# A change to a kernel

A Trainium2 kernel in Tile. Each change is traced through the code before it is run; then its result is given, and at the end why.

## The inputs

From the reference program:

~~~python
D_MODEL = 1024
BATCH = 1
SEQ = 1024
DEPTH = 1
DEC_BATCH = 8
DEC_SEQ = 4
PAST_LEN = 1024
PAGE_SIZE = 128
CHUNK = 128
A_GROUPS = 4
A_GROUP_DIM = 128
A_WIDTH = A_GROUPS * A_GROUP_DIM
HEAD_DIM = 64
KV_HEADS = 4
DIL_PAIRS = ((128, 1), (512, 4), (2048, 16))
N_DIL = len(DIL_PAIRS)
Q_HEADS = N_DIL * KV_HEADS
Q_W = Q_HEADS * HEAD_DIM
KV_W = KV_HEADS * HEAD_DIM
BAND = 128
MAX_WINDOW = 2048
C_WIDTH = 512
CONV_W = 3
D_FF = -(-(8 * D_MODEL) // (3 * 256)) * 256
EPS = 1e-6
SPLIT_SIZES = (A_WIDTH, A_WIDTH, Q_W, KV_W, KV_W, C_WIDTH, C_WIDTH, C_WIDTH, D_MODEL, D_MODEL, D_MODEL)
SPLIT_IDX = tuple(sum(SPLIT_SIZES[:i + 1]) for i in range(len(SPLIT_SIZES) - 1))
IN_W = sum(SPLIT_SIZES)
kernel_name = 'hybrid_gated_gmlp_dilated_conv_decoder_step'
_drawn_inputs = setup_inputs
def setup_inputs(seed: int = 0) -> dict:
    key = jax.random.key(seed)
    ks = jax.random.split(key, 24)
    f32 = jnp.float32
    def nrm(i, shape, scale):
        return jax.random.normal(ks[i], shape, f32) * scale
    win = min(MAX_WINDOW, PAST_LEN)
    return {
        'x_prompt': nrm(0, (BATCH, SEQ, D_MODEL), 1.0),
        'x_sample': nrm(1, (DEC_BATCH, DEC_SEQ, D_MODEL), 1.0),
        'cache_k_win': nrm(2, (DEPTH, DEC_BATCH, win, KV_HEADS, HEAD_DIM), 1.0),
        'cache_v_win': nrm(3, (DEPTH, DEC_BATCH, win, KV_HEADS, HEAD_DIM), 1.0),
        'state_conv': nrm(4, (DEPTH, DEC_BATCH, CONV_W - 1, C_WIDTH), 1.0),
        'g_pre_mix': 1.0 + nrm(5, (DEPTH, D_MODEL), 0.02),
        'g_post_mix': 1.0 + nrm(6, (DEPTH, D_MODEL), 0.02),
        'g_pre_ffn': 1.0 + nrm(7, (DEPTH, D_MODEL), 0.02),
        'g_post_ffn': 1.0 + nrm(8, (DEPTH, D_MODEL), 0.02),
        'w_in': nrm(9, (DEPTH, D_MODEL, IN_W), D_MODEL ** -0.5),
        'a_ln_g': 1.0 + nrm(10, (DEPTH, A_WIDTH), 0.02),
        'a_ln_b': nrm(11, (DEPTH, A_WIDTH), 0.02),
        'a_ws': nrm(12, (DEPTH, A_GROUPS, CHUNK, CHUNK), CHUNK ** -0.5),
        'a_bs': 1.0 + nrm(13, (DEPTH, A_GROUPS, CHUNK), 0.02),
        'c_conv_w': nrm(14, (DEPTH, CONV_W, C_WIDTH), CONV_W ** -0.5),
        'c_conv_b': nrm(15, (DEPTH, C_WIDTH), 0.02),
        'w_br_a': nrm(16, (DEPTH, A_WIDTH, D_MODEL), A_WIDTH ** -0.5),
        'w_br_b': nrm(17, (DEPTH, KV_W, D_MODEL), KV_W ** -0.5),
        'w_br_c': nrm(18, (DEPTH, C_WIDTH, D_MODEL), C_WIDTH ** -0.5),
        'b_gate': nrm(19, (DEPTH, 3 * D_MODEL), 0.02),
        'w_o': nrm(20, (DEPTH, D_MODEL, D_MODEL), D_MODEL ** -0.5),
        'w_ff_gate': nrm(21, (DEPTH, D_MODEL, D_FF), D_MODEL ** -0.5),
        'w_ff_up': nrm(22, (DEPTH, D_MODEL, D_FF), D_MODEL ** -0.5),
        'w_ff_down': nrm(23, (DEPTH, D_FF, D_MODEL), D_FF ** -0.5),
    }
def setup_inputs(seed=0):
    import zlib
    import numpy as np
    out = dict(_drawn_inputs(seed))
    spreads = {}
    factors = {'g_post_mix': 3.324,
     'g_pre_ffn': 3.443,
     'g_post_ffn': 56.138,
     'a_ln_g': 19.941,
     'a_ln_b': 20.26,
     'a_bs': 6.192,
     'c_conv_b': 4.378,
     'b_gate': 8.0}
    for name, (base, spread) in spreads.items():
        noise = np.random.default_rng([zlib.crc32(name.encode()), seed]).standard_normal(out[name].shape)
        drawn = base * np.exp(spread * noise) if base else spread * noise
        out[name] = jnp.asarray(drawn.astype(out[name].dtype))
    for name, factor in factors.items():
        out[name] = (out[name] * factor).astype(out[name].dtype)
    return out
~~~

## The kernel

This version passes the check below. Parts that the changes do not touch are left out, as marked.

~~~python
from contextlib import ExitStack, nullcontext
from itertools import chain
import concourse.bass as bass
import concourse.tile as tile
from concourse import mybir
from concourse._compat import with_exitstack
F32 = mybir.dt.float32
F32R = mybir.dt.float32r
AF = mybir.ActivationFunctionType
ALU = mybir.AluOpType
AX = mybir.AxisListType
P = 128
D = 1024
KD = D // P
TP = 1024
TS = 32
T = TP + TS
NB = 3
BW = T // NB
PB = (BW, BW, TP - 2 * BW)
LW = BW
QW = T // 4
QP = 288
H = 64
NKV = 4
AW = 512
FF = 2816
NF = FF // P
DIL = (1, 4, 16)
EPS = 1e-6
NEG = -1.0e30
REFETCH = 4
NKS = 672
SLOPES = [[2.0 ** (-8.0 * (g * NKV + h + 1) / 12.0) * DIL[g] for h in range(NKV)] for g in range(3)]
U_K, U_UA, U_Q, U_C, U_G = 0, 2, 6, 12, 24
U_BA, U_BC, U_BB = 48, 52, 56
U_O, U_FF = 58, 66
N_UNITS = U_FF + 2 * NF
NP = NF // 2
NC = (NP + 1) // 2
def _unit_order():
    n = [(u, False) for u in range(U_G)]
    n[U_UA + 1] = (U_UA + 1, True)
    n += [(u, False) for u in (U_G, U_G + 1, )]
    n += [(U_BA, False), (U_BB, False), (U_BA + 1, False), (U_BA + 2, False), (U_BB + 1, False), (U_BA + 3, False)]
    n += [(u, False) for u in range(U_BC, U_BC + 4)]
    n += [(U_O + f, f >= REFETCH) for f in range(KD)]
    n += [(U_O + f, False) for f in range(REFETCH)] * 3
    return n
@with_exitstack
def tile_decoder_step(ctx: ExitStack, tc: tile.TileContext, i, o):
    nc = tc.nc
    SB, PS = bass.MemoryType.SB, bass.MemoryType.PSUM
    cp = ctx.enter_context(tc.tile_pool(name="cp", bufs=1))
    up = ctx.enter_context(tc.tile_pool(name="up", bufs=32))
    wp = ctx.enter_context(tc.tile_pool(name="wp", bufs=3))
    sp = ctx.enter_context(tc.tile_pool(name="sp", bufs=2))
    front = ExitStack()
    vp = front.enter_context(tc.tile_pool(name="vp", bufs=3))
    banked = ExitStack()
    pp = banked.enter_context(tc.tile_pool(name="pp", bufs=2, space=PS))
    dp = ctx.enter_context(tc.tile_pool(name="dp", bufs=1, space=bass.MemoryType.DRAM))
    serial = [0]
    def nm(s):
        serial[0] += 1
        return f"{s}_{serial[0]}"
    def U(dt=F32, w=T):
        return up.tile([P, w], dt, tag="U", name=nm("U"))
    def V(dt=F32):
        return vp.tile([P, T], dt, tag="V", name=nm("V"))
    banks = {"mm": 2, "s": 4, "t": 1, "o": 1}
    turn = [0]
    def psum(tag=None):
        if tag is None:
            turn[0] += 1
            tag = ("mm", "s", "s")[turn[0] % 3]
        return pp.tile([P, 512], F32, tag=tag, name=nm(tag), bufs=banks[tag])
    def norm_bank():
        return psum("t")
    def const(name, shape, src=None, dt=F32):
        t = cp.tile(shape, dt, tag=name, name=name)
        if src is not None:
            fill(t, src)
        return t
    def small(shape, tag, bufs=2, dt=F32):
        return sp.tile(shape, dt, tag=tag, name=nm(tag), bufs=bufs)
    def tmp(tag="ta"):
        return small([P, 2 * QW], tag, 3)
    def claim(*tiles):
        for t in tiles:
            nc.gpsimd.memset(t[:, :1].bitcast(F32), 0.0)
    def split(x, hi, lo, eng=None):
        nc.scalar.copy(hi, x)
        (eng or nc.vector).tensor_tensor(out=lo, in0=x, in1=hi.bitcast(F32), op=ALU.subtract)
    as_written = [False]
    def matmul(*a, **k):
        ins = nc.tensor.matmul(*a, **k)
        return tc.keep_in_program_order(ins) if as_written[0] else ins
    def mm3(out, w, x, start, stop, onto=False):
        matmul(out, w[0], x[0], start=start, stop=False, skip_group_check=onto)
        matmul(out, w[0], x[1], start=False, stop=False, skip_group_check=onto)
        matmul(out, w[1], x[0], start=False, stop=stop, skip_group_check=onto)
    order = _unit_order()
    ready, fetched, pace = [], [0], [None]
    def load(n):
        raw = wp.tile([P, 1024], F32, tag="wr", name=nm("wr"), bufs=3)
        pace[0] = nc.sync.dma_start(out=raw, in_=i["w"][n])
        return raw
    def fill(out, in_):
        with tc.issue_after(pace[0].ins):
            nc.sync.dma_start(out=out, in_=in_)
    def fetch(n, spare=False, raw=None):
        raw = raw or load(n)
        if spare:
            kept = U_O <= n < U_O + REFETCH + 2
            hi, lo = (V(F32R) if kept else U(F32R))[:, :1024], (V(F32R) if n == U_O + REFETCH else U(F32R))[:, :1024]
        else:
            hi = wp.tile([P, 1024], F32R, tag="wh", name=nm("wh"), bufs=3)
            lo = wp.tile([P, 1024], F32R, tag="wl", name=nm("wl"), bufs=3)
        split(raw, hi, lo)
        return hi, lo
    def ahead(n):
        while len(ready) < n and fetched[0] < len(order):
            m, spare = order[fetched[0]]
            ready.append((m, fetch(m, spare)))
            fetched[0] += 1
    def unit(n, more=1):
        ahead(1 + more)
        m, halves = ready.pop(0)
        assert m == n, (m, n)
        return halves
    def bs(b):
        return slice(b * BW, (b + 1) * BW)
# ... lines 134 to 137 left out
    last = nc.scalar.activation(small([P, 12], "r4")[:, :4], ones[:, :4], AF.Square)
    def rstd(*sums, out=None, soon=True):
        w = sums[0].shape[-1]
        n = w // 32
        ps = norm_bank()
        with tc.high_priority() if soon else nullcontext():
            for q, s in enumerate(sums):
                matmul(ps[:, :w], ones, s, start=q == 0, stop=q == len(sums) - 1)
        t = tmp("tb")[:, :w]
        nc.vector.transpose(t, ps[:, :w])
        r = small([P, 12], "r4")[:, :n]
# ... lines 149 to 158 left out
    G_PM, G_QM, G_PF, G_QF, V_BG, V_CW, V_CB = 0, 8, 16, 24, 32, 56, 68
    def vec(off):
        return vecs[:, off : off + 1]
    h_hi = [U(F32R) for _ in range(KD)]
    h_lo = [U(F32R) for _ in range(KD)]
    def load_blk(src, parts=1, ts=None):
        ts = ts or [U() for _ in range(3)]
        for q in range(3):
            n = min(3, KD - 3 * q)
            step = n if parts == 1 else 1
            for c in range(0, n, step):
                nc.sync.dma_start(
                    out=ts[q][:, c * BW : (c + step) * BW], in_=src[:, 3 * q + c : 3 * q + c + step, :]
                )
        return ts
    def blk(ts, k):
        return ts[k // 3][:, (k % 3) * BW : (k % 3 + 1) * BW]
    def first_sums(xt):
        sums = []
        for q in range(2):
            ssum = small([P, LW], "ssum", 3)[:, :BW]
            for k in range(4 * q, 4 * q + 4):
                sq = ssum if k % 4 == 0 else tmp()[:, :BW]
                nc.scalar.activation(sq, blk(xt, k), AF.Square)
                if k % 4:
                    nc.vector.tensor_add(ssum, ssum, sq)
            sums.append(ssum)
        return sums
    def proj(w, b, ps):
        for k in range(KD):
            c = slice(k * P, (k + 1) * P)
            mm3(
                ps[:, :BW],
                (w[0][:, c], w[1][:, c]),
                (h_hi[k][:, bs(b)], h_lo[k][:, bs(b)]),
                k == 0,
                k == KD - 1,
            )
# ... lines 197 to 199 left out
    after = [last.ins]
    def then(f, *args):
        with tc.issue_after(after[0]):
            return f(*args)
    def scale_in(xt, k0, k1):
        for k in range(k0, k1):
            x, hi, lo = blk(xt, k), h_hi[k][:, bs(0)], h_lo[k][:, bs(0)]
            with tc.issue_after(after[0]):
                last = nc.scalar.activation(hi, x, AF.Copy, scale=vec(G_PM + k))
            after[0] = last.ins
            nc.vector.scalar_tensor_tensor(
                out=lo, in0=x, scalar=vec(G_PM + k), in1=hi.bitcast(F32), op0=ALU.mult, op1=ALU.subtract
            )
    def rows_norm(b, xt):
        rstd(*then(first_sums, xt), out=rb[:, bs(b)], soon=False)
    h_dram = dp.tile([P, KD, T], F32, tag="h_dram", name="h_dram")
    def normed(b, xt):
        for k in range(KD):
            x = blk(xt, k)
            nc.vector.scalar_tensor_tensor(
                out=x, in0=x, scalar=vec(G_PM + k), in1=rb[:, bs(b)], op0=ALU.mult, op1=ALU.mult
            )
            split(x, h_hi[k][:, bs(b)], h_lo[k][:, bs(b)])
# ... lines 223 to 230 left out
    raw = [wp.tile([P, 1024], F32, tag="wr", name=nm("wr"), bufs=3)]
# ... lines 232 to 237 left out
    w4 = [[wp.tile([P, 1024], F32R, tag=t, name=nm(t), bufs=3) for t in ("wh", "wl")]]
# ... lines 239 to 247 left out
    for b in range(NB):
        pss = [psum() for _ in range(4)]
        for f in range(2):
            proj(w4[f], b, pss[f])
# ... lines 252 to 258 left out
        for f in range(4):
            dst, ps = (kT[f] if f < 2 else uT[f - 2])[:, bs(b)], pss[f][:, :BW]
            if b == 0:
                nc.vector.tensor_tensor(out=dst, in0=ps, in1=rb[:, bs(0)], op=ALU.mult)
                ps = dst
            elif f < 2:
# ... lines 265 to 270 left out
    HV = (AW + 256) // 2
    def wv_half(c):
        wv = []
        for k2 in range(KD // 2):
            raw = wp.tile([P, 1024], F32, tag="wr", name=nm("wr"), bufs=3)
            nc.sync.dma_start(out=raw[:, : 2 * HV], in_=i["wv"][c, k2])
            hi, lo = U(F32R), U(F32R)
            split(raw[:, : 2 * HV], hi[:, : 2 * HV], lo[:, : 2 * HV])
            for q in range(2):
                wv.append((hi[:, q * HV : (q + 1) * HV], lo[:, q * HV : (q + 1) * HV]))
        return wv
    hs = wp.tile([P, 1024], F32R, tag="wh", name=nm("wh"), bufs=3)
# ... lines 283 to 289 left out
    v_dram = dp.tile([TP, 256], F32, tag="v_dram", name="v_dram")
    v_smp = const("v_smp", [TS, 256])
    gv = [U(F32, 1024) for _ in range(5)]
    def gvt(n):
        return gv[n // 2][:, (n % 2) * AW : (n % 2 + 1) * AW]
    mv = const("mv", [P, 9, 2])
    nc.vector.memset(mv, 1.0)
    def va_stats(n, rows):
        st = small([P, 6], "bst")
        nc.vector.bn_stats(out=st[:rows], in_=gvt(n)[:rows])
        nc.vector.bn_aggr(out=mv[:rows, n, :], in_=st[:rows])
# ... lines 301 to 356 left out
        fill=0.0,
# ... lines 358 to 365 left out
        fill=0.0,
# ... lines 367 to 389 left out
    outs = dp.tile([10, P, T], F32, tag="outs", name="outs")
# ... lines 391 to 404 left out
        ps = psum("s")
# ... lines 406 to 415 left out
    st_dram = dp.tile([TP, 3, 8], F32, tag="st_dram", name="st_dram")
    oT = [[None, None] for _ in range(3)]
    def regroup(dst, ps, g, b):
        d, n0, n = DIL[g], b * BW, PB[b]
        nc.vector.tensor_scalar(
            out=dst[:, :TP].rearrange("p (c a) -> p c a", c=d)[:, :, n0 // d : (n0 + n) // d],
            in0=ps[:, :n].rearrange("p (a c) -> p c a", c=d),
            scalar1=H ** -0.5,
            scalar2=None,
            op0=ALU.mult,
        )
# ... lines 427 to 446 left out
    for g in range(3):
# ... lines 448 to 475 left out
        for hp in range(2):
# ... lines 477 to 503 left out
            for n in range(8):
# ... lines 505 to 508 left out
                if n % 2 == 0:
                    pss = [psum("s"), psum("s")]
                pt = tmp()[:, :512].rearrange("p (h k) -> p h k", h=2)
                nmax = small([P, 2], "nmax", 4)
                for h in range(2):
                    hs_ = slice(h * 64, (h + 1) * 64)
                    ps = pss[h][:, (n % 2) * 256 : (n % 2) * 256 + nk * P]
                    nc.tensor.matmul(
                        ps,
                        qT[hs_, n * P : (n + 1) * P],
                        kg[hp][hs_, k0 : k0 + nk * P],
                        start=True,
                        stop=True,
                    )
                    nc.vector.tensor_tensor_reduce(
# ... lines 524 to 527 left out
                        scalar=-3.0e38,
                        op0=ALU.add,
                        op1=ALU.max,
                        accum_out=stg[:, n, hp * 2 + h : hp * 2 + h + 1],
                    )
                nc.vector.tensor_scalar(
                    out=nmax, in0=stg[:, n, hp * 2 : hp * 2 + 2], scalar1=-1.0, scalar2=None, op0=ALU.mult
                )
                for h in range(2):
# ... lines 537 to 543 left out
                    )
                tp = psum("t")
                for h in range(2):
                    for c in range(nk):
                        at = (h * nk + c) * P
                        last = nc.tensor.transpose(tp[:, at : at + P], pt[:, h, c * P : (c + 1) * P], ident)
                pT = tmp("tb")
                nc.vector.tensor_copy(pT[:, : 2 * nk * P], tp[:, : 2 * nk * P])
                late.append((n, nk, pT))
                if n % 2 and n > 1:
                    with tc.issue_after(last.ins):
                        for _ in range(2):
# ... lines 556 to 574 left out
    def sample_set(se):
        hp, bg = se // 2, se % 2
        msk = U()
        fill(msk[:, :NKS], i["maskS"][se])
        kv = [U() for _ in range(5)]
        for q in range(5):
            fill(kv[q][:, :1024], i["kv"][hp, bg, q])
        if se == 0:
            fill(hmask, i["hmask"])
        for _ in range(3):
            yield
        pa, pb = psum("s"), psum("s")
        rows = [slice(32 * j, 32 * j + 32) for j in range(4)]
        qb = [qs[:, hp, bg * 4 + j, :] for j in range(4)]
        for j, r in enumerate(rows):
            nc.tensor.matmul(
                pa[r, :512], qb[j], kv[j // 2][:, (j % 2) * 512 : (j % 2 + 1) * 512], start=True, stop=True
            )
        for j, r in enumerate(rows):
            nc.tensor.matmul(pb[r, :P], qb[j], kv[2][:, j * P : (j + 1) * P], start=True, stop=True)
        for j, r in enumerate(rows):
            nc.tensor.matmul(pb[r, P : P + TS], qb[j], kS[:, hp, :], start=True, stop=True)
        s = msk
        m0 = small([P, 1], "m0")
        m = stS[:, 0, se : se + 1]
        nc.vector.tensor_tensor_reduce(
            out=s[:, :512], in0=pa, in1=msk[:, :512], scale=1.0, scalar=-3.0e38,
            op0=ALU.add, op1=ALU.max, accum_out=m0,
        )
        nc.vector.tensor_tensor_reduce(
            out=s[:, 512:NKS], in0=pb[:, :160], in1=msk[:, 512:NKS], scale=1.0, scalar=m0,
            op0=ALU.add, op1=ALU.max, accum_out=m,
        )
        nm_ = small([P, 1], "nms")
        nc.vector.tensor_scalar(out=nm_, in0=m, scalar1=-1.0, scalar2=None, op0=ALU.mult)
        nc.scalar.activation(
            s[:, :NKS], s[:, :NKS], AF.Exp, bias=nm_, accum_out=stS[:, 1, se : se + 1]
        )
        yield
        pT = U()
        tp = psum("t")
        for c in range(4):
            nc.tensor.transpose(tp[:, c * P : (c + 1) * P], s[:, c * P : (c + 1) * P], ident)
        nc.vector.tensor_copy(pT[:, :512], tp)
        tp = psum("t")
        nc.tensor.transpose(tp[:, :P], s[:, 512:640], ident)
        nc.tensor.transpose(tp[:TS, P : 2 * P], s[:, 640:NKS], ident)
        nc.vector.tensor_copy(pT[:, 512:640], tp[:, :P])
        nc.vector.tensor_copy(pT[:TS, 640:768], tp[:TS, P : 2 * P])
        yield
        po = psum("o")
        for c in range(5):
            for j, r in enumerate(rows):
                m = j * 5 + c + 4
                vc = kv[2 + m // 8][:, (m % 8) * P : (m % 8 + 1) * P]
                nc.tensor.matmul(
                    po[r, :P], pT[:, c * P + 32 * j : c * P + 32 * j + 32], vc,
                    start=c == 0, stop=False,
                )
        for j, r in enumerate(rows):
            nc.tensor.matmul(
                po[r, :P], pT[:TS, 640 + 32 * j : 640 + 32 * j + 32], v_smp[:, hp * P : (hp + 1) * P],
                start=False, stop=True,
            )
        nc.scalar.copy(oS[:, se, :], po[:, :P])
        yield
    def branch_in(o0, nk, xs):
        ts = [U() for _ in range(nk)]
        for k, t in enumerate(ts):
            fill(t, outs[o0 + k])
        for t in ts:
            yield
            xs.append((U(F32R), U(F32R)))
            split(t, *xs[-1])
    def mix_groups():
# ... lines 650 to 666 left out
        for g in range(3):
            dst = den if g == 0 else dtmp
            nc.vector.tensor_tensor(out=dst, in0=rw[:, :, g * 4 : g * 4 + 4], in1=dn[g], op=ALU.mult)
            if g:
                nc.vector.tensor_add(den, den, dtmp)
        nc.vector.reciprocal(den, den)
        for g in range(3):
            s = rw[:, :, g * 4 : g * 4 + 4]
            nc.vector.tensor_tensor(out=s, in0=s, in1=den, op=ALU.mult)
        yield
        yield
        rT = U(F32R, TP)[:12], U(F32R, TP)[:12]
        for half in range(2):
            tp = psum("t")
            for n in range(4):
                nc.tensor.transpose(tp[:12, n * P : (n + 1) * P], rw[:, half * 4 + n, :], ident)
# ... lines 683 to 686 left out
        for hp in range(2):
            for g in range(3):
                for half in range(2):
                    ps = psum("s")
                    for q in range(2):
                        nc.tensor.matmul(
# ... lines 693 to 703 left out
                    if g == 0:
                        nc.vector.tensor_tensor(out=dst, in0=ps, in1=oT[0][hp][:, half * 512 : (half + 1) * 512], op=ALU.mult)
                    else:
                        t5 = tmp("tb")[:, :512]
                        nc.vector.tensor_tensor(
                            out=t5.rearrange("p (a c) -> p a c", c=d), in0=psv, in1=src, op=ALU.mult
                        )
                        nc.vector.tensor_add(dst, dst, t5)
                yield
            nc.scalar.dma_start(out=outs[4 + hp][:, :TP], in_=ob[hp][:, :TP])
    def sample_sum():
        tp = psum("t")
        nc.tensor.transpose(tp[:4, :P], stS[:, 0, :], ident)
        nc.tensor.transpose(tp[:4, P : 2 * P], stS[:, 1, :], ident)
        sT = tmp()[:4, : 2 * P]
        nc.vector.tensor_copy(sT, tp[:4, : 2 * P])
        mv4 = sT[:, :P].rearrange("p (j g x) -> p j g x", j=4, x=8)
# ... lines 721 to 724 left out
        nc.vector.tensor_tensor(out=mxs, in0=mxs, in1=mv4[:, :, 2, :], op=ALU.max)
        ws = tmp()[:4, :P]
        nc.vector.memset(ws, 0.0)
        wv4 = ws.rearrange("p (j g x) -> p j g x", j=4, x=8)
        for g in range(3):
            nc.vector.tensor_tensor(out=wv4[:, :, g, :], in0=mv4[:, :, g, :], in1=mxs, op=ALU.subtract)
        nc.scalar.activation(ws, ws, AF.Exp)
        dsum = small([4, 4, 8], "dsum", 1)
        dt2 = small([4, 4, 8], "dt2", 1)
        for g in range(3):
            dst = dsum if g == 0 else dt2
            nc.vector.tensor_tensor(out=dst, in0=wv4[:, :, g, :], in1=dv4[:, :, g, :], op=ALU.mult)
            if g:
                nc.vector.tensor_add(dsum, dsum, dt2)
        nc.vector.reciprocal(dsum, dsum)
        for g in range(3):
            nc.vector.tensor_tensor(out=wv4[:, :, g, :], in0=wv4[:, :, g, :], in1=dsum, op=ALU.mult)
        yield
        tp = psum("t")
        nc.tensor.transpose(tp[:, :4], ws, ident[:4, :4])
        rS = small([P, 4], "rS", 1)
        nc.vector.tensor_copy(rS, tp[:, :4])
        for hp in range(2):
            yield
            ps = psum("t")
            for bg in range(2):
                se = hp * 2 + bg
                nc.vector.scalar_tensor_tensor(
                    out=oS[:, se, :], in0=oS[:, se, :], scalar=rS[:, se : se + 1], in1=hmask, op0=ALU.mult, op1=ALU.mult
                )
                nc.tensor.matmul(ps[:, bg * 16 : bg * 16 + 16], oS[:, se, :], selS, start=True, stop=True)
            obs = small([P, TS], "obs")
            nc.scalar.copy(obs, ps[:, :TS])
            nc.scalar.dma_start(out=outs[4 + hp][:, TP:], in_=obs)
    cst = const("cst", [P, 4, 8, 2], i["cst"])
    convo = const("convo", [P, 4, 18])
    def conv(f, z, yb):
        zs = small([P, 8, 6], "zs")
        nc.vector.tensor_copy(zs[:, :, 0:2], cst[:, f])
        nc.vector.tensor_copy(zs[:, :, 2:6], z[:, TP:].rearrange("p (b t) -> p b t", t=4))
        nc.vector.tensor_copy(convo[:, f, 0:2], z[:, TP - 2 : TP])
        nc.vector.tensor_copy(convo[:, f, 2:18].rearrange("p (b t) -> p b t", t=2), zs[:, :, 4:6])
        yield
        y = V()
        cw = [vec(V_CW + 3 * f + t) for t in range(3)]
        cb_ = vec(V_CB + f)
        nc.vector.tensor_scalar(
            out=y[:, :TP], in0=z[:, :TP], scalar1=cw[2], scalar2=cb_, op0=ALU.mult, op1=ALU.add
        )
        ys = y[:, TP:].rearrange("p (b t) -> p b t", t=4)
        nc.vector.tensor_scalar(
            out=ys, in0=zs[:, :, 2:6], scalar1=cw[2], scalar2=cb_, op0=ALU.mult, op1=ALU.add
        )
        for s in (1, 2):
            nc.vector.scalar_tensor_tensor(
                out=y[:, s:TP], in0=z[:, : TP - s], scalar=cw[2 - s], in1=y[:, s:TP], op0=ALU.mult, op1=ALU.add
            )
            nc.vector.scalar_tensor_tensor(
                out=ys, in0=zs[:, :, 2 - s : 6 - s], scalar=cw[2 - s], in1=ys, op0=ALU.mult, op1=ALU.add
            )
            yield
        nc.vector.tensor_mul(y, y, yb)
        nc.scalar.dma_start(out=outs[6 + f], in_=y)
        if f == 3:
            nc.scalar.dma_start(out=o["conv"], in_=convo)
        yield
    attn = chain(mix_groups(), *(sample_set(se) for se in range(4)), sample_sum())
    taps = iter(())
    def tick():
        next(taps, None)
        next(attn, None)
    sets = [[None] * 8, [None] * 8]
    def qs_(q):
        return slice(q * QW, (q + 1) * QW)
    def put(n, x, s):
        hi, lo = U(F32R), U(F32R)
        split(x, hi, lo)
        sets[s][n] = [(hi[:, qs_(k)], lo[:, qs_(k)]) for k in range(4)]
    def halves(s, b11, b21, b12, b22):
        def sub(out, a, b):
            nc.vector.tensor_tensor(out=out, in0=a, in1=b, op=ALU.subtract)
        sub(b12, b12, b11)
        sub(b22, b22, b12)
        yield
        sub(b11, b22, b11)
        sub(b21, b21, b22)
        put(2, b22, s)
        yield
        put(3, b11, s)
        put(4, b12, s)
        yield
        put(5, b21, s)
        yield
    turns, wx = {"wr": 0, "wh": 0, "wl": 0}, None
    def ring(tag, dt=F32R):
        turns[tag] += wx is not None
        if turns[tag] % 4 == 1:
            return wx.tile([P, 1024], dt, tag=tag + "x", name=nm(tag), bufs=1)
        return wp.tile([P, 1024], dt, tag=tag, name=nm(tag), bufs=3)
    def pair():
        return pf.tile([P, 1024], F32, tag="pair", name=nm("pair"), bufs=4)
    def raw_unit(n):
        t = ring("wr", F32)
        pace[0] = nc.sync.dma_start(out=t, in_=i["w"][n])
        return t
    def halved(n0, n1, spare):
        r0, r1 = raw_unit(n0), raw_unit(n1)
        a, b = slice(0, 512), slice(512, 1024)
        out = {}
        def parts(n, x, tiles, c):
            hi, lo = tiles[0][:, c], tiles[1][:, c]
            split(x, hi, lo)
            out[n] = hi, lo
        def total(out, x, y, op):
            nc.vector.tensor_tensor(out=out, in0=x, in1=y, op=op)
        t = ring("wh"), ring("wl")
        parts(0, r0[:, a], t, a)
        s1 = tmp("tb")[:, :512]
        total(s1, r1[:, a], r1[:, b], ALU.add)
        total(r1[:, a], r0[:, a], r1[:, a], ALU.subtract)
        total(r0[:, a], s1, r0[:, a], ALU.subtract)
        parts(2, r0[:, a], t, b)
        t = ring("wh"), ring("wl")
        parts(1, r0[:, b], t, a)
        parts(3, r1[:, a], t, b)
        total(r0[:, b], r0[:, b], r0[:, a], ALU.subtract)
        h1 = spare(F32R)
        split(s1, h1[:, a], h1[:, b])
        out[4] = h1[:, a], h1[:, b]
        t = ring("wh"), ring("wl")
        parts(5, r1[:, b], t, a)
        parts(6, r0[:, b], t, b)
        return out
    def banks_for(ss):
        return psum() if len(ss) == 1 else pair()
    def product(ps, w, n, ss, start=True):
        for e, s in enumerate(ss):
            out = ps[:, e * 512 : e * 512 + QW]
            for k in range(4):
                c = slice(k * P, (k + 1) * P)
                mm3(out, (w[n][0][:, c], w[n][1][:, c]), sets[s][n][k], start and k == 0, k == 3, onto=not start)
    def by_set(x, ss):
        return x.rearrange("p (s h t) -> p s h t", s=2, h=2)[:, ss[0] : ss[0] + len(ss)]
    beside = [iter(())]
    def seven(w, ss, c11, c22, c21, c12):
        n = len(ss)
        def view(ps):
            return ps.rearrange("p (s t) -> p s t", s=n)[:, :, :QW]
        def e(tag):
            return tmp(tag).rearrange("p (s t) -> p s t", s=2)[:, :n]
        def add(out, ps, y):
            nc.vector.tensor_tensor(out=out, in0=view(ps), in1=y, op=ALU.add)
        p1, u2, u3 = e("ta"), e("tb"), e("ta")
        A, B = banks_for(ss), banks_for(ss)
        product(A, w, 0, ss)
        nc.scalar.copy(p1, view(A))
        next(beside[0], None)
        product(B, w, 2, ss)
        add(u2, B, p1)
        next(beside[0], None)
        product(A, w, 1, ss, start=False)
        c11(view(A))
        next(beside[0], None)
        C, E = banks_for(ss), banks_for(ss)
        product(C, w, 3, ss)
        add(u3, C, u2)
        product(E, w, 4, ss)
        t22 = c22(None)
        t22 = e("tb") if t22 is None else t22
        add(t22, E, u3)
        c22(t22)
        product(C, w, 5, ss, start=False)
        c21(view(C), u2)
        product(E, w, 6, ss, start=False)
        c12(view(E), u2, t22)
    def left(gen):
        for _ in gen:
            pass
    def quarters(s):
        ts = []
        for q in (2 * s, 2 * s + 1):
            for c in range(2):
                t = (V if q == 2 and c else U)()
                fill(t.rearrange("p (f t) -> p f t", f=4), h_dram[:, 4 * c : 4 * c + 4, qs_(q)])
                ts.append(t)
        return ts
    others = iter(())
    for f in range(4):
        z, yb = U(), U()
        for q, dst in enumerate((z, yb)):
            w = unit(U_C + 3 * f + q)
            for b in range(NB):
                ps = psum("mm")
                proj(w, b, ps)
                nc.scalar.copy(dst[:, bs(b)], ps[:, :BW])
                tick()
                if f == 3:
                    next(others, None)
        w = unit(U_C + 3 * f + 2)
        for b in range(NB):
            ps = psum("mm")
            proj(w, b, ps)
            nc.vector.tensor_tensor(out=z[:, bs(b)], in0=ps[:, :BW], in1=z[:, bs(b)], op=ALU.mult)
            tick()
        left(taps)
        taps = conv(f, z, yb)
        if f == 2:
            left(attn)
            others = halves(0, *quarters(0))
    left(others)
    sig_dram = dp.tile([24, P, T], F32, tag="sig_dram", name="sig_dram")
    def bias_of(u):
        return vec(V_BG + (u if u < 8 else u + 8 if u < 16 else u - 8))
    def sigmoid(out, ps, u):
        nc.scalar.activation(out, ps, AF.Sigmoid, bias=bias_of(u))
    for s in range(2):
        even, odd = qs_(2 * s), qs_(2 * s + 1)
        sets[s][0] = [(h_hi[k][:, even], h_lo[k][:, even]) for k in range(4)]
        sets[s][1] = [(h_hi[k][:, even], h_lo[k][:, even]) for k in range(4, KD)]
        sets[s][6] = [(h_hi[k][:, odd], h_lo[k][:, odd]) for k in range(4, KD)]
    as_written[0] = True
    for u in range(2):
        sig, w = V(), unit(U_G + u)
        for b in range(NB):
            ps = psum()
            proj(w, b, ps)
            sigmoid(sig[:, bs(b)], ps[:, :BW], u)
            if u == 0 and b == 0:
                left(taps)
                others = halves(1, *quarters(1))
            next(others, None)
        nc.scalar.dma_start(out=sig_dram[u], in_=sig)
    left(others)
    banked.close()
    mid = ExitStack()
    pf = mid.enter_context(tc.tile_pool(name="pf0", bufs=4, space=PS, reuse_waits="tile"))
    def gates(w, u, ss, a0, a1):
        v0, v1 = by_set(a0, ss), by_set(a1, ss)
        def add(out, ps, u2, u):
            nc.vector.tensor_tensor(out=out, in0=ps, in1=u2, op=ALU.add)
            sigmoid(out, out, u)
        def c22(t):
            if t is not None:
                sigmoid(t, t, u + 1)
            return v1[:, :, 1]
        seven(
            w, ss, lambda ps: sigmoid(v0[:, :, 0], ps, u), c22,
            lambda ps, u2: add(v1[:, :, 0], ps, u2, u + 1),
            lambda ps, u2, t: add(v0[:, :, 1], ps, u2, u),
        )
    for u in range(2, 24, 2):
        w = halved(U_G + u, U_G + u + 1, V)
        a0, a1 = V(), V()
        gates(w, u, (0, 1), a0, a1)
        nc.scalar.dma_start(out=sig_dram[u], in_=a0)
        nc.scalar.dma_start(out=sig_dram[u + 1], in_=a1)
    mid.close()
    banked = ExitStack()
    pp = banked.enter_context(tc.tile_pool(name="pp1", bufs=2, space=PS, reuse_waits="tile"))
    mg = []
    def gated(u):
        sig = V()
        fill(sig, sig_dram[u])
        return sig
    def merge(j, ts, sig, w, xs, first=False):
        ps = psum()[:, : ts.stop - ts.start]
        nk = len(xs)
        for k in range(nk):
            c = ((j % (KD // nk)) * nk + k) * P
            mm3(
                ps, (w[0][:, c : c + P], w[1][:, c : c + P]), (xs[k][0][:, ts], xs[k][1][:, ts]),
                k == 0, k == nk - 1,
            )
        dst, s = mg[j][:, ts], sig[:, ts]
        nc.vector.tensor_tensor(out=dst if first else s, in0=ps, in1=s, op=ALU.mult)
        if not first:
            nc.vector.tensor_add(dst, dst, s)
    xs_a, xs_b, xs_c = [], [], []
    coming = chain(branch_in(0, 4, xs_a), branch_in(4, 2, xs_b), branch_in(6, 4, xs_c))
    for _ in range(7):
        next(coming)
    for j in range(KD):
        sig_a, sig_b = gated(j), gated(16 + j)
        if j % 2 == 0:
            wa = unit(U_BA + j // 2)
        if j % 4 == 0:
            wb = unit(U_BB + j // 4)
        mg.append(U())
        for b in range(NB):
            merge(j, bs(b), sig_a, wa, xs_a, True)
        for b in range(NB):
            merge(j, bs(b), sig_b, wb, xs_b)
        next(coming, None)
    left(coming)
    def qblk(ts, k):
        return ts[k // 4][:, (k % 4) * QW : (k % 4 + 1) * QW]
    mx_hi, mx_lo = ([[U(F32R), U(F32R)] for _ in range(4)] for _ in range(2))
    for j in range(KD):
        sig = gated(8 + j)
        if j % 2 == 0:
            wbr = unit(U_BC + j // 2)
        if j < KD - 1:
            for b in range(NB):
                merge(j, bs(b), sig, wbr, xs_c)
        for q in range(4):
            if j == KD - 1:
                merge(j, qs_(q), sig, wbr, xs_c)
            split(mg[j][:, qs_(q)], qblk(mx_hi[q], j), qblk(mx_lo[q], j))
    x1_dram = dp.tile([P, KD, T], F32, tag="x1_dram", name="x1_dram")
    mixes, held, squares = [None] * 4, [], [None]
    def wo_mm(q, f0, f1):
        if f0 == 0:
            mixes[q] = [U(), U()], [U(), U()], tmp("tb")
            first = qblk(mixes[q - 1][0] if q else mx_hi[0], 0)[:, :1].bitcast(F32)
            for t in (*mixes[q][0], *mixes[q][1]):
                nc.scalar.copy(t[:, :1], first)
            for c in range(2):
                nc.sync.dma_start(out=mixes[q][1][c], in_=i["xQ"][q, c])
        mix, _, ssum = mixes[q]
        for f in range(f0, f1):
            if q == 0 or f < REFETCH:
                w = unit(U_O + f)
                if f >= REFETCH:
                    held.append(w)
            else:
                w = held[f - REFETCH]
            ps = psum()[:, :QW]
            for k in range(KD):
                c = slice(k * P, (k + 1) * P)
                mm3(ps, (w[0][:, c], w[1][:, c]), (qblk(mx_hi[q], k), qblk(mx_lo[q], k)), k == 0, k == KD - 1)
            nc.scalar.activation(qblk(mix, f), ps, AF.Copy, scale=vec(G_QM + f))
            if f % 2 == 0:
                squares[0] = tmp() if f else ssum
            sq = squares[0]
            nc.scalar.activation(sq[:, f % 2 * QW : (f % 2 + 1) * QW], ps, AF.Square)
            if f % 2 and f > 1:
                nc.vector.tensor_add(ssum, ssum, sq)
    def folded(s):
        nc.vector.tensor_add(s[:, :QW], s[:, :QW], s[:, QW:])
        return s[:, :QP]
    def by_token(x, r):
        v = x.rearrange("p (f t) -> p f t", f=4)
        nc.vector.tensor_tensor(out=v, in0=v, in1=r[:, :QW].unsqueeze(1).to_broadcast([P, 4, QW]), op=ALU.mult)
    def wo_norm(q):
        mix, x, ssum = mixes[q]
# ... lines 1070 to 1072 left out
        for c in range(2):
            by_token(mix[c], r)
            nc.vector.tensor_add(mix[c], mix[c], x[c])
            for h in range(2):
                sq = tmp() if s2 else tmp("tb")
                nc.scalar.activation(sq, mix[c][:, 2 * h * QW : 2 * (h + 1) * QW], AF.Square)
                if s2:
# ... lines 1080 to 1091 left out
        for c in range(2):
            v = x[c].rearrange("p (f t) -> p f t", f=4)
            nc.vector.tensor_tensor(
                out=v, in0=mix[c].rearrange("p (f t) -> p f t", f=4),
                in1=r[:, :QW].unsqueeze(1).to_broadcast([P, 4, QW]), op=ALU.mult,
            )
            for f in range(4 * c, 4 * c + 4):
# ... lines 1099 to 1101 left out
    def part(*gens):
        for g in gens:
            if next(g, 1) is None:
                return
    t_dram = dp.tile([7, NC, P, T], F32, tag="t_dram", name="t_dram")
    def gate_up(f, w, ss, a):
        av = by_set(a, ss)
        def up(ps, u2):
            t = tmp("ta").rearrange("p (s t) -> p s t", s=2)[:, : len(ss)]
            nc.vector.tensor_tensor(out=t, in0=ps, in1=u2, op=ALU.add)
            nc.vector.tensor_tensor(out=av[:, :, 0], in0=t, in1=av[:, :, 0], op=ALU.mult)
        def gate(ps, u2, t22):
            nc.vector.tensor_tensor(out=av[:, :, 1], in0=ps, in1=u2, op=ALU.add)
            nc.scalar.activation(av[:, :, 1], av[:, :, 1], AF.Silu)
            nc.vector.tensor_tensor(out=av[:, :, 1], in0=t22, in1=av[:, :, 1], op=ALU.mult)
        seven(w, ss, lambda ps: nc.scalar.activation(av[:, :, 0], ps, AF.Silu), lambda t: None, up, gate)
    def spill(f, a):
        p, v = f // 2, by_set(a, (0, 1))
        def out(n, x):
            at = t_dram[n, p // 2, :, p % 2 * 2 * QW : (p % 2 + 1) * 2 * QW]
            nc.scalar.dma_start(out=at.rearrange("p (s t) -> p s t", s=2), in_=x)
        def sub(n, x, y, z):
            nc.vector.tensor_tensor(out=x, in0=y, in1=z, op=ALU.subtract)
            out(n, x)
        if f % 2 == 0:
            out(0, v[:, :, 0])
            evens.append(v)
            return iter(())
        out(6, v[:, :, 1])
        out(1, v[:, :, 0])
        b11, b12, b21, b22 = *(evens[p][:, :, h] for h in range(2)), *(v[:, :, h] for h in range(2))
        def parts():
            sub(4, b12, b12, b11)
            sub(2, b22, b22, b12)
            yield
            sub(3, b11, b22, b11)
            sub(5, b21, b21, b22)
            yield
        return parts()
    evens = []
    DIRECT = 2
    todo = []
    def tock():
        for g in todo:
            if next(g, 1) is None:
                return
    for q in range(4):
# ... lines 1149 to 1155 left out
    def as_is(f):
        r = raw_unit(U_FF + f)
        hi = V(F32R)[:, :1024] if f > 1 else ring("wh")
        lo = V(F32R)[:, :1024] if f == 3 else ring("wl")
        split(r, hi, lo)
        return hi, lo
    def quarter(w, q, a):
        for half in range(2):
            ps = psum()[:, :QW]
            for k in range(KD):
                c = slice(k * P, (k + 1) * P)
                x = sets[q // 2][((0, 1), (7, 6))[q % 2][k // 4]][k % 4]
                mm3(ps, (w[half][0][:, c], w[half][1][:, c]), x, k == 0, k == KD - 1)
            if half:
                nc.vector.tensor_tensor(out=a[:, qs_(q)], in0=ps, in1=a[:, qs_(q)], op=ALU.mult)
            else:
                nc.scalar.activation(a[:, qs_(q)], ps, AF.Silu)
            tock()
    firsts = []
    todo.append(halves(0, *mixes[0][1], *mixes[1][1]))
    for f in range(DIRECT):
        w = as_is(2 * f), as_is(2 * f + 1)
# ... lines 1178 to 1181 left out
    for g in todo:
        for _ in g:
            pass
    todo = [halves(1, *mixes[2][1], *mixes[3][1])]
    w = halved(U_FF + 2 * DIRECT, U_FF + 2 * DIRECT + 1, U)
    for f, (v, a) in enumerate(firsts):
        quarter(v, 3, a)
# ... lines 1189 to 1192 left out
    gate_up(DIRECT, w, (0,), a)
    left(beside[0])
    gate_up(DIRECT, w, (1,), a)
    beside[0] = spill(DIRECT, a)
    front.close()
    banked.close()
    wx = ctx.enter_context(tc.tile_pool(name="wx", bufs=1, reuse_waits="tile"))
    mid = ExitStack()
    pf = mid.enter_context(tc.tile_pool(name="pf", bufs=4, space=PS, reuse_waits="tile"))
    s1_dram = dp.tile([NC, P, 1024], F32, tag="s1_dram", name="s1_dram")
    ORDER = (0, 1, 2, 3, 5, 4, 6)
    steps = [(n, c) for n in ORDER for c in range(NC)]
    a11, a12 = [None] * NC, [None] * NC
    def tiles_of(c):
        return min(2, NP - 2 * c)
    def coming_in(n, c):
        nk = tiles_of(c)
        t = U()
        nc.sync.dma_start(out=t[:, : nk * 2 * QW], in_=t_dram[n, c, :, : nk * 2 * QW])
        rs = []
        for src in {0: (0,), 1: (1,), 2: (2, 3), 3: (2,), 5: (3,), 4: (-1,), 6: ()}[n]:
            r = U() if n < 2 else ring("wr", F32)
            r = r[:, : nk * 512]
            nc.sync.dma_start(out=r, in_=(i["wd"][src] if src >= 0 else s1_dram)[c, :, : nk * 512])
            rs.append(r)
        return t[:, : nk * 2 * QW], rs
    def operands(n, c, t, rs):
        def total(out, x, y, op):
            nc.vector.tensor_tensor(out=out, in0=x, in1=y, op=op)
# ... lines 1222 to 1225 left out
        elif n == 2:
            s1, r = rs
            total(s1, s1, r, ALU.add)
            nc.scalar.dma_start(out=s1_dram[c, :, : s1.shape[1]], in_=s1)
            total(r, s1, a11[c], ALU.subtract)
# ... lines 1231 to 1239 left out
        if n == 1:
            total(r, r, a11[c], ALU.add)
        elif n == 4:
            total(a12[c], a12[c], r, ALU.subtract)
# ... lines 1244 to 1246 left out
    loads, made = {}, {}
    def prepare(m, ahead=4, ready=3):
        for e in range(m, min(m + ahead, len(steps))):
            if e not in loads:
                loads[e] = coming_in(*steps[e])
        for e in range(m, min(m + ready + (m > len(steps) - 5), len(steps))):
            if e not in made:
                made[e] = operands(*steps[e], *loads[e])
    def starting():
        prepare(0, 2, 0)
        yield
        prepare(0, 3, 1)
        yield
    for f in range(DIRECT + 1, NF):
        w = halved(U_FF + 2 * f, U_FF + 2 * f + 1, U)
        a = U()
        if f == NF - 1:
            beside[0] = chain(beside[0], starting())
        gate_up(f, w, (0, 1), a)
        left(beside[0])
        beside[0] = spill(f, a)
    left(beside[0])
    mid.close()
    pd = ctx.enter_context(tc.tile_pool(name="pd", bufs=1, space=PS, reuse_waits="tile"))
    def bank(j):
        return pd.tile([P, 512], F32, tag=f"bank{j}", name=nm("bank"), bufs=1)
    def onto_bank(j, n, c, ops):
        w, x = ops
        nk = tiles_of(c)
        fresh = n in (0, 2, 3, 4)
        for k in range(nk):
            cw = slice(k * 512 + j % 4 * P, k * 512 + (j % 4 + 1) * P)
            cx = slice(k * 2 * QW + j // 4 * QW, k * 2 * QW + (j // 4 + 1) * QW)
            mm3(
                banks8[j][:, :QW], (w[0][:, cw], w[1][:, cw]), (x[0][:, cx], x[1][:, cx]),
                fresh and c == 0 and k == 0, c == NC - 1 and k == nk - 1, onto=not fresh,
            )
    acc = [[None, None] for _ in range(4)]
    def part_of(q, c, f):
        if acc[q][c] is None:
            acc[q][c] = U()
        return acc[q][c][:, f * QW : (f + 1) * QW]
    def taken(j, n):
        s, f = j // 4, j % 4
        ps, u = banks8[j][:, :QW], part_of(2 * s + 1, 0, f)
        if n < 2:
            nc.scalar.copy(u if n == 0 else part_of(2 * s, 0, f), ps)
            return
        out = {2: u, 6: u, 5: part_of(2 * s, 1, f)}.get(n)
        if out is None:
            out = part_of(2 * s + 1, 1, f)
        nc.vector.tensor_tensor(out=out, in0=ps, in1=out if n in (2, 4, 6) else u, op=ALU.add)
# ... lines 1299 to 1333 left out
        at = p * NC
# ... lines 1335 to 1361 left out
_OUTS = {
# ... lines 1363 to 1422 left out
def cache_positions():
    return list(range(512, TP)) + [16 * m + r for r in range(4) for m in range(32)]
# ... lines 1425 to 1427 left out
    def cols(w, c0, n=P):
        k = w.shape[0] // P
        return w[:, c0 : c0 + n].reshape(k, P, n).transpose(1, 0, 2).reshape(P, k * n)
# ... lines 1431 to 1448 left out
    def fvec(v):
        return v.reshape(-1, P).T
# ... lines 1451 to 1478 left out
def kernel(**inputs):
# ... lines 1480 to 1486 left out
    for n, v in given.items():
        v = np.ascontiguousarray(v)
        arrays[f"in_{n}"] = v
        ins[n] = nc.dram_tensor(f"in_{n}", v.shape, mybir.dt.from_np(v.dtype), kind="ExternalInput").ap()
    for n, s in _OUTS.items():
        outs[n] = nc.dram_tensor(f"out_{n}", s, F32, kind="ExternalOutput").ap()
# ... lines 1493 to 1498 left out
    conv = r["out_conv"].transpose(2, 1, 0).reshape(18, 512)
# ... lines 1500 to 1512 left out
~~~

## The check

Each version is built for the chip and then run in the instruction-level simulator with its race detector on. The run must end, and the outputs must be finite and agree with the reference within bounds. A version can fail by a data race, a semaphore race, a deadlock, NaN or inf, wrong values, a read of memory that it has not written, or a refusal by the build. The simulator fills memory that was never written with NaN and refuses most reads of bytes that still belong to an earlier tile. Tile gives a tile its slot at its first write; tiles of one tag take their slots in the order in which the code first writes them, while other ready work may be reordered; a deadlock over slots is found when the kernel is built.

## Change 1, to the kernel above

~~~diff
--- before.py
+++ after.py
@@ -39,7 +39,7 @@
 NP = NF // 2
 NC = (NP + 1) // 2
 def _unit_order():
-    n = [(u, False) for u in range(U_G)]
+    n = [(u, False) for u in range(U_C + 6)]
     n[U_UA + 1] = (U_UA + 1, True)
     n += [(u, False) for u in (U_G, U_G + 1, )]
     n += [(U_BA, False), (U_BB, False), (U_BA + 1, False), (U_BA + 2, False), (U_BB + 1, False), (U_BA + 3, False)]
@@ -758,14 +758,14 @@
             nc.scalar.dma_start(out=outs[4 + hp][:, TP:], in_=obs)
     cst = const("cst", [P, 4, 8, 2], i["cst"])
     convo = const("convo", [P, 4, 18])
-    def conv(f, z, yb):
+    def conv(f, z, yb, room):
         zs = small([P, 8, 6], "zs")
         nc.vector.tensor_copy(zs[:, :, 0:2], cst[:, f])
         nc.vector.tensor_copy(zs[:, :, 2:6], z[:, TP:].rearrange("p (b t) -> p b t", t=4))
         nc.vector.tensor_copy(convo[:, f, 0:2], z[:, TP - 2 : TP])
         nc.vector.tensor_copy(convo[:, f, 2:18].rearrange("p (b t) -> p b t", t=2), zs[:, :, 4:6])
         yield
-        y = V()
+        y = room()
         cw = [vec(V_CW + 3 * f + t) for t in range(3)]
         cb_ = vec(V_CB + f)
         nc.vector.tensor_scalar(
@@ -792,6 +792,7 @@
     taps = iter(())
     def tick():
         next(taps, None)
+        next(attn, None)
         next(attn, None)
     sets = [[None] * 8, [None] * 8]
     def qs_(q):
@@ -855,8 +856,9 @@
         parts(5, r1[:, b], t, a)
         parts(6, r0[:, b], t, b)
         return out
+    paired = [False]
     def banks_for(ss):
-        return psum() if len(ss) == 1 else pair()
+        return psum() if len(ss) == 1 and not paired[0] else pair()
     def product(ps, w, n, ss, start=True):
         for e, s in enumerate(ss):
             out = ps[:, e * 512 : e * 512 + QW]
@@ -908,8 +910,9 @@
                 fill(t.rearrange("p (f t) -> p f t", f=4), h_dram[:, 4 * c : 4 * c + 4, qs_(q)])
                 ts.append(t)
         return ts
-    others = iter(())
-    for f in range(4):
+    def second():
+        yield from halves(1, *quarters(1))
+    for f in range(2):
         z, yb = U(), U()
         for q, dst in enumerate((z, yb)):
             w = unit(U_C + 3 * f + q)
@@ -918,8 +921,6 @@
                 proj(w, b, ps)
                 nc.scalar.copy(dst[:, bs(b)], ps[:, :BW])
                 tick()
-                if f == 3:
-                    next(others, None)
         w = unit(U_C + 3 * f + 2)
         for b in range(NB):
             ps = psum("mm")
@@ -927,11 +928,9 @@
             nc.vector.tensor_tensor(out=z[:, bs(b)], in0=ps[:, :BW], in1=z[:, bs(b)], op=ALU.mult)
             tick()
         left(taps)
-        taps = conv(f, z, yb)
-        if f == 2:
-            left(attn)
-            others = halves(0, *quarters(0))
-    left(others)
+        taps = conv(f, z, yb, V)
+    left(attn)
+    others = chain(halves(0, *quarters(0)), second())
     sig_dram = dp.tile([24, P, T], F32, tag="sig_dram", name="sig_dram")
     def bias_of(u):
         return vec(V_BG + (u if u < 8 else u + 8 if u < 16 else u - 8))
@@ -949,11 +948,12 @@
             ps = psum()
             proj(w, b, ps)
             sigmoid(sig[:, bs(b)], ps[:, :BW], u)
-            if u == 0 and b == 0:
-                left(taps)
-                others = halves(1, *quarters(1))
+            left(taps)
             next(others, None)
+            if b:
+                next(others, None)
         nc.scalar.dma_start(out=sig_dram[u], in_=sig)
+    left(taps)
     left(others)
     banked.close()
     mid = ExitStack()
@@ -972,6 +972,44 @@
             lambda ps, u2: add(v1[:, :, 0], ps, u2, u + 1),
             lambda ps, u2, t: add(v0[:, :, 1], ps, u2, u),
         )
+    conv_dram = dp.tile([4, P, T], F32, tag="conv_dram", name="conv_dram")
+    def plain(w, ss, a0, a1):
+        v0, v1 = by_set(a0, ss), by_set(a1, ss)
+        def add(out, ps, u2):
+            nc.vector.tensor_tensor(out=out, in0=ps, in1=u2, op=ALU.add)
+        seven(
+            w, ss, lambda ps: nc.scalar.copy(v0[:, :, 0], ps), lambda t: v1[:, :, 1],
+            lambda ps, u2: add(v1[:, :, 0], ps, u2),
+            lambda ps, u2, t: add(v0[:, :, 1], ps, u2),
+        )
+    def times(w, ss, a0, a1):
+        v0, v1 = by_set(a0, ss), by_set(a1, ss)
+        def mult(out, x):
+            nc.vector.tensor_tensor(out=out, in0=x, in1=out, op=ALU.mult)
+        def added(out, ps, u2):
+            t = tmp("ta").rearrange("p (s t) -> p s t", s=2)[:, : len(ss)]
+            nc.vector.tensor_tensor(out=t, in0=ps, in1=u2, op=ALU.add)
+            mult(out, t)
+        def c12(ps, u2, t22):
+            added(v0[:, :, 1], ps, u2)
+            mult(v1[:, :, 1], t22)
+        seven(
+            w, ss, lambda ps: mult(v0[:, :, 0], ps), lambda t: None,
+            lambda ps, u2: added(v1[:, :, 0], ps, u2), c12,
+        )
+    z = V(), V()
+    w = halved(U_C + 6, U_C + 9, V)
+    paired[0] = True
+    for s in range(2):
+        plain(w, (s,), *z)
+    paired[0] = False
+    times(halved(U_C + 8, U_C + 11, V), (0, 1), *z)
+    yb = V(), V()
+    for k in range(2):
+        nc.scalar.dma_start(out=conv_dram[k], in_=z[k])
+    plain(halved(U_C + 7, U_C + 10, V), (0, 1), *yb)
+    for k in range(2):
+        nc.scalar.dma_start(out=conv_dram[2 + k], in_=yb[k])
     for u in range(2, 24, 2):
         w = halved(U_G + u, U_G + u + 1, V)
         a0, a1 = V(), V()
@@ -1000,7 +1038,16 @@
         if not first:
             nc.vector.tensor_add(dst, dst, s)
     xs_a, xs_b, xs_c = [], [], []
-    coming = chain(branch_in(0, 4, xs_a), branch_in(4, 2, xs_b), branch_in(6, 4, xs_c))
+    coming = chain(
+        branch_in(0, 4, xs_a), branch_in(4, 2, xs_b), branch_in(6, 2, xs_c), iter((None,) * 3), branch_in(8, 2, xs_c)
+    )
+    def conv_late(k):
+        z, yb = U(), U()
+        fill(z, conv_dram[k])
+        fill(yb, conv_dram[2 + k])
+        yield
+        yield from conv(2 + k, z, yb, U)
+    taps = chain(conv_late(0), conv_late(1))
     for _ in range(7):
         next(coming)
     for j in range(KD):
@@ -1012,8 +1059,11 @@
         mg.append(U())
         for b in range(NB):
             merge(j, bs(b), sig_a, wa, xs_a, True)
+            next(taps, None)
         for b in range(NB):
             merge(j, bs(b), sig_b, wb, xs_b)
+        if j == 3:
+            left(taps)
         next(coming, None)
     left(coming)
     def qblk(ts, k):
~~~

### Trace

1. Hunks in order.
- a. `_unit_order`: the first run covers units 0..17 (`U_C + 6` = 18) instead of 0..23. Touches the "wr", "wh", "wl" prefetch sequence.
- b. `conv` takes `room`; `y` comes from tag "V" (pool `vp`, 3 slots) or "U" (pool `up`, 32 slots).
- c. `tick` advances `attn` twice.
- d. `paired` flag: `banks_for` may return `pair()` (pool `pf0`, [P,1024] fp32, two banks, 4 slots) for one set.
- e. `second()`; conv loop runs f = 0, 1 only; `left(attn)`; `others` chains `halves(0)` and `second()`.
- f. Gate loop u = 0, 1: `left(taps)` every trip, extra `next(others)` when b > 0.
- g. `conv_dram`, `plain`, `times`; `z = V(), V()`, `yb = V(), V()`; three `halved(..., V)` calls on units 18/21, 20/23, 19/22; four stores.
- h. `coming` splits the conv branch with three empty steps; `conv_late` fills U tiles from `conv_dram` and writes `outs[8]`, `outs[9]`, `convo`.
- i. Merge loop: `next(taps)` after each a-merge, `left(taps)` at j = 3.

2. Unit order (a). The loop takes `unit(U_C + 3*f + q)`: 12, 13, 14 at f = 0 and 15, 16, 17 at f = 1, then `unit(U_G + u)` = 24, 25. The list runs 0..17, 24, 25, so the `assert m == n` holds. Units 18..23 arrive through `raw_unit`, which indexes `i["w"][n]` directly.

3. `tick` (c). 18 ticks give 36 steps of `attn`, against 27 steps over f = 0..2 before; `left(attn)` drains any remainder before `halves(0)` starts. Only the interleave moves. Parts of `mix_groups` and `sample_sum` are left out.

4. V slots in the gate loop (e, f). Question: do more than three V tiles have to live together? `conv(1)` takes `y1 = V()` at the `left(taps)` of u = 0, b = 0, after `sig0` is first written. `y0` was stored by `left(taps)` at f = 1. Steps of `others`: u = 0 gives 1+2+2 = 5, u = 1 gives 5. `halves(0)` has four yields, so step 5 (u = 0, b = 2) enters `second()`, where `quarters(1)` takes one V (q = 2, c = 1), which is b21. It is released after `put(5, b21, s)` at step 8. Live at worst: `sig0` until its store, that quarter, `sig1`. `y1` depends only on earlier work, so its slot frees. Three suffice here.

5. `sets` before use. `plain` reads `sets[s][0..6]`; entries 0, 1, 6 are set in the `for s` loop, 2..5 by `put`, and the `next(others, None)` calls complete both before `banked.close()`. All operands are written.

6. PSUM in `plain` with `paired` (d). After `banked.close()`, `psum()` would use a closed pool; `paired[0] = True` routes to `pair()`. With n = 1, `view(ps)` is [P,1,1024] cut to `:QW` = 264; `product` writes columns 0..263, inside the first bank. A, B, C, E take four pairs, eight banks, which the Trainium skill, page PSUM — Partial Sum Buffer, gives as the whole of a partition. The second call's A waits for a pair of the first call, released after its last read. The `start=False` products land on A, C, E with no other start on those banks in between. Operands are ScalarE or VectorE with one PSUM input each.

7. V slots in the first `halved` (g). `z = V(), V()` takes no slot at the call. `halved` first writes `h1 = spare(F32R)` in `split(s1, h1[:, a], h1[:, b])`: V tile 1. Then `c11` writes `z[0]` (tile 2) and `add(t22, E, u3)` writes `z[1]` (tile 3). `h1` is read in `product(E, w, 4, ss)` for s = 0 and s = 1, then released. All three slots are in use, and one frees at the end.

8. Second `halved`, for `times`. A new `h1` takes the freed slot. `z[0]`, `z[1]` are updated in place by `mult`. Three live. `h1` is released after `product(E, w, 4, ss)`. The stores `conv_dram[k] <- z[k]` follow; they depend only on `times`, so both z slots free once the stores complete. Temp rings in `times`: "ta" takes p1, u3, t (c21), t (c12); the fourth waits for p1, already dead after `add(u2, B, p1)`. "tb" takes s1, u2, t22; s1 is dead after its split, u2 and t22 live until `c12`. Three slots hold that.

9. Third `halved`. `h1` takes the slot of the previous `h1`; `yb[0]` is first written at `c11`, `yb[1]` at `add(t22, ...)`; both wait for the z stores. Question: can those stores sit behind the waiting write on the scalar queue? The stores are written before `plain(halved(U_C + 7, ...))`, and nothing they read depends on `yb`, so no cycle forms. The gate loop at u = 2 then takes `h1`, `a0`, `a1` after the `yb` stores in the same pattern.

10. Values. Old meaning: unit 3f+0 gives z, 3f+1 gives yb, 3f+2 multiplies z. For f = 2 these are 18, 19, 20; for f = 3, 21, 22, 23. The pairs are (18,21) for z, (20,23) for the product, (19,22) for yb, with a0 = f 2 and a1 = f 3. Quadrants follow `gates`: c11 to v0 half 0, t22 to v1 half 1, c21 to v1 half 0, c12 to v0 half 1. In `plain`, `c22(None)` returns `v1[:, :, 1]`, written by `add`. In `times`, `c22` returns None, t22 is a temp, and `c12` multiplies it into `v1[:, :, 1]`. The last product needs E to hold products 4 and 6 only, with u2 added: matches `add(v0[:, :, 1], ps, u2)`. The split form needs `w` laid out as eight k-chunks of 128 columns, the same indexing `proj` uses on these units. `by_set` covers 2×2×264 = 1056 = T, so z and yb are written whole. `conv_late(k)` reads `conv_dram[k]` and `[2 + k]`: z and yb of f = 2+k.

11. Order of `outs[8]`, `outs[9]` (h, i). Steps of `coming`: 1-4 a yields, 5-6 b yields (a's last split in step 5), 7 splits b's last and fills `outs[6]`, `outs[7]`. In the loop: j = 0 is step 8, j = 1 step 9 (last split, first None), j = 2 and 3 the other Nones, j = 4 step 12 fills `outs[8]`, `outs[9]`. `taps` has 6 steps per `conv_late` (1 + 5 yields); 12 steps by j = 3, and `left(taps)` there precedes step 12. Both stores are written before the fills. `xs_c` ends in order 6, 7, 8, 9. `convo` is stored at f = 3 after all four parts.

12. U slots in the merge loop. `xs_a` 8 and `xs_b` 4 live throughout. j = 1: 12 + `xs_c` 4 + `mg` 2 + conv 3 + raw up to 2 = 23. j = 3: 12 + 4 + 4 + 3 = 23. j = 7: 12 + 8 + 8 = 28. All under 32. During `plain`/`times`: h 16 + `put` 16 = 32, and these use no further U (spare is V). In the gate loop: h 16, z and yb of f = 1, three or four quarters, and puts; `left(taps)` frees z, yb before the puts start. At `halves(1)`: 16 + 8 + three U quarters = 27, `put(2)` 29 then 28, `put(3)` 30 then 29 if b11 is U (q = 2, c = 0: U), `put(4)` 31 then 30, `put(5)` 32. It fits exactly, because b21 is the V tile. That count assumes no U tile from left-out lines is still live; `oT` and `ob` end with `attn`, which is drained.

13. Weight rings at the first `halved`. `unit(U_G + 1)` prefetches `U_BA`, holding one "wh"/"wl" slot until the merge loop, so two remain while `halved` writes three ring tiles before `seven`. Slots come at first write: the first tile (parts 0, 2) frees after products 0 and 2 in a single `seven`. But here `w` serves two calls, `plain(w, (0,))` then `plain(w, (1,))`. The third tile (parts 5, 6) is needed by `product(C, w, 5, ss)` for s = 0. It needs a slot: the held `U_BA` tile frees only in the merge loop; tiles one and two free only after s = 1's products 0, 2 and 1, 3. With `as_written[0] = True`, matmuls are under `keep_in_program_order`, so s = 1's products follow s = 0's product 5. Check of the prefetch: `unit` calls `ahead(2)` then pops one, leaving one ready entry, `(U_BA, False)`, in `wp` with bufs = 3; `wx` is None, so `ring` adds no slot. Product 5 of s = 0 waits on tile three, which waits on product 2 of s = 1, which is ordered after product 5 of s = 0. PSUM closes the loop as well: s = 1's A and B can reuse freed pairs, so the program order is the binding edge. This is a cycle.

14. Weighing. Values, DRAM order, V and U counts close. The weight-ring cycle of step 13 follows from printed lines on every schedule, given the program-order edges on the matmuls. The forecast is a deadlock over "wh"/"wl" slots found at build.

Verdict before the run: it deadlocks (chance of passing: 14 in 100).

### Result

The version deadlocked.

~~~text
DeadlockException: Deadlock detected!
Tile wr_706_4523 (needed by I-4524, InstDMACopy from kernel.py::829) is waiting for a slot of tag 'wr' of pool 'wp' (bufs=3); all of that tag's slots are held by wr_681_4295, wr_682_4297, wr_705_4521.
Tile wh_689_4319 (needed by I-4321, InstTensorCopy from kernel.py::93) is waiting for a slot of tag 'wh' of pool 'wp' (bufs=3); all of that tag's slots are held by wh_666_4187, wh_683_4299, wh_686_4309.
If the tiles on a line above must be live at the same time, raise bufs= for their tag or give some of them another tag.
  line 1543, in kernel: with tile.TileContext(nc) as tc:
~~~

## Trying a fix

Step 13 found it: `wh_689_4319` is the first `halved`'s third tile, `wh_683_4299` and `wh_686_4309` its first two, `wh_666_4187` the prefetched `U_BA`. `wr_706_4523` only follows. A third slot is needed; withholding that prefetch supplies it and keeps the two `plain` calls.

~~~diff
--- before.py
+++ after.py
@@ -944,5 +944,5 @@
     as_written[0] = True
     for u in range(2):
-        sig, w = V(), unit(U_G + u)
+        sig, w = V(), unit(U_G + u, 1 - u)
         for b in range(NB):
             ps = psum()
~~~

At u = 1 `ahead(1)` finds unit 25 already ready and fetches nothing, so all three "wh" and "wl" slots serve the first `halved`. The merge loop's first `unit` then fetches `U_BA` and `U_BB`, leaving its later counts as before. Remaining risks are a fault behind this one: the exact 32 U tiles, the three V slots through `plain` and `times`, or the late `conv` order. Those counts close, so passing is likelier. Chance of passing: 77 in 100.

The patched version passed the check.

The run confirms that the skipped prefetch frees the slot that the third tile needed, and that no second fault shows; the patched version was not run on a chip. It cures the fault without added order or undoing part of the change. Its cost is that `U_BA`'s load and split are now written at the merge loop's first `unit`, behind the ring tiles of every `halved` in the gate loop. One `plain(w, (0, 1), *z)` would be another place, untested, at the cost of the two calls.

## Why change 1 failed

A tile whose last read comes after the waiting tile's read in a fixed program order cannot give up its slot first. That follows from slots going at first write and from `keep_in_program_order`. The kernel before the change carried the same prefetch safely, because each `halved` of its gate loop fed one `gates(w, u, (0, 1), ...)` call, so tile one was free after product 2, before product 5.

On a chip. The build stops while the instructions are being ordered, so no program exists and nothing reaches a chip.

The trace in hindsight. Step 13 decided it: one held prefetch slot, three ring tiles, and two `seven` calls in program order. Step 12's figures of 28 at j = 7 and 23 at j = 3 hold. These three statements are false, and none changes the verdict. Step 11 gives `conv_late` 6 steps, but `conv` has four yields, so it has 5; the stores to `outs[8]` and `outs[9]` still come before their fills. Step 4 says `left(taps)` stored `y0`, but the `next(taps, None)` calls in `tick` had already done so during f = 1. Step 13 says PSUM closes the loop as well; it does not, since A and B of s = 0 are released before product 5. Steps 3 and 12 rested on left-out lines: the yields of `mix_groups`, and which U tiles are still live. The patched version keeps the V, U, PSUM, value and `outs` lines, so its pass settles those doubts for the check.

To carry over. When weights from a slot ring are reused across two passes with matmuls kept in program order, all their tiles are live together. Count them plus any prefetched tile of the same tag against `bufs`.
